# A change to a kernel

A Trainium2 kernel in raw Bass. Each change is traced through the code before it is run; then its result is given, and at the end why.

## The inputs

From the reference program:

~~~python
D_MODEL = 1024
BATCH = 1
SEQ = 256
DEPTH = 2
MEM_LEN = 256
EPS = 1e-6
SB_HEADS = 8
SB_HEAD_DIM = 64
SB_WIDTH = SB_HEADS * SB_HEAD_DIM
SB_BLOCK = 128
GLA_HEADS = 4
GLA_DK = 64
GLA_DV = 128
GLA_KW = GLA_HEADS * GLA_DK
GLA_VW = GLA_HEADS * GLA_DV
GLA_GATE_RANK = 16
GLA_GATE_TAU = 16.0
GLA_CHUNK = 64
CA_HEADS = 4
CA_HEAD_DIM = 128
CA_WIDTH = CA_HEADS * CA_HEAD_DIM
N_BRANCH = 3
IN_SPLITS = (SB_WIDTH, SB_WIDTH, SB_WIDTH, GLA_KW, GLA_KW, GLA_VW, GLA_GATE_RANK, GLA_VW, CA_WIDTH, N_BRANCH * D_MODEL)
IN_WIDTH = 3 * SB_WIDTH + 2 * GLA_KW + 2 * GLA_VW + GLA_GATE_RANK + CA_WIDTH + N_BRANCH * D_MODEL
D_FF = 2816
N_EXPERTS = 8
TOP_K = 2
D_FF_EXPERT = 3584
N_DENSE = (DEPTH + 1) // 2
N_MOE = DEPTH // 2
kernel_name = 'hybrid_sb_gla_memxattn_moe_trunk'
_drawn_inputs = setup_inputs
def setup_inputs(seed: int = 0) -> dict:
    key = jax.random.key(seed)
    ks = jax.random.split(key, 24)
    f32 = jnp.float32
    L = DEPTH
    def nrm(k, shape, fan_in):
        return jax.random.normal(k, shape, f32) * (fan_in ** -0.5)
    def gain(k, shape):
        return 1.0 + 0.1 * jax.random.normal(k, shape, f32)
    return {
        'x': jax.random.normal(ks[0], (BATCH, SEQ, D_MODEL), f32),
        'mem': jax.random.normal(ks[1], (BATCH, MEM_LEN, D_MODEL), f32),
        'mix_norm_g': gain(ks[2], (L, D_MODEL)),
        'w_in': nrm(ks[3], (L, D_MODEL, IN_WIDTH), D_MODEL),
        'sb_q_g': gain(ks[4], (L, SB_HEAD_DIM)),
        'sb_k_g': gain(ks[5], (L, SB_HEAD_DIM)),
        'gla_a_up': nrm(ks[6], (L, GLA_GATE_RANK, GLA_KW), GLA_GATE_RANK),
        'gla_a_b': 0.1 * jax.random.normal(ks[7], (L, GLA_KW), f32),
        'gla_o_g': gain(ks[8], (L, GLA_DV)),
        'ca_q_g': gain(ks[9], (L, CA_HEAD_DIM)),
        'ca_k_g': gain(ks[10], (L, CA_HEAD_DIM)),
        'mem_norm_g': gain(ks[11], (L, D_MODEL)),
        'w_mem_kv': nrm(ks[12], (L, D_MODEL, 2 * CA_WIDTH), D_MODEL),
        'w_br_sb': nrm(ks[13], (L, SB_WIDTH, D_MODEL), SB_WIDTH),
        'w_br_gla': nrm(ks[14], (L, GLA_VW, D_MODEL), GLA_VW),
        'w_br_ca': nrm(ks[15], (L, CA_WIDTH, D_MODEL), CA_WIDTH),
        'w_out': nrm(ks[16], (L, D_MODEL, D_MODEL), D_MODEL),
        'ffn_norm_g': gain(ks[17], (L, D_MODEL)),
        'ff_w_gate_up': nrm(ks[18], (N_DENSE, D_MODEL, 2 * D_FF), D_MODEL),
        'ff_w_down': nrm(ks[19], (N_DENSE, D_FF, D_MODEL), D_FF),
        'moe_w_router': nrm(ks[20], (N_MOE, D_MODEL, N_EXPERTS), D_MODEL),
        'moe_w_gate_up': nrm(ks[21], (N_MOE, N_EXPERTS, D_MODEL, 2 * D_FF_EXPERT), D_MODEL),
        'moe_w_down': nrm(ks[22], (N_MOE, N_EXPERTS, D_FF_EXPERT, D_MODEL), D_FF_EXPERT),
    }
def setup_inputs(seed=0):
    import zlib
    import numpy as np
    out = dict(_drawn_inputs(seed))
    spreads = {}
    factors = {'ca_q_g': 2.844}
    for name, (base, spread) in spreads.items():
        noise = np.random.default_rng([zlib.crc32(name.encode()), seed]).standard_normal(out[name].shape)
        drawn = base * np.exp(spread * noise) if base else spread * noise
        out[name] = __import__('jax').numpy.asarray(drawn.astype(out[name].dtype))
    for name, factor in factors.items():
        out[name] = (out[name] * factor).astype(out[name].dtype)
    return out
~~~

## The kernel

This version passes the check below. Parts that the changes do not touch are left out, as marked.

~~~python
from contextlib import ExitStack
import concourse.bass as bass
from concourse import mybir
F32 = mybir.dt.float32
F32R = mybir.dt.float32r
I32 = mybir.dt.int32
U32 = mybir.dt.uint32
ALU = mybir.AluOpType
ACT = mybir.ActivationFunctionType
AX = mybir.AxisListType
P = 128
SEQ, DM, MEM = 256, 1024, 256
NT = SEQ // P
KT = DM // P
LAYERS = 2
EPS = 1e-6
BW = 512
SB_HEADS, SB_DH = 8, 64
GLA_HEADS, GLA_DK, GLA_DV, GLA_CHUNK, GATE_RANK, GATE_TAU = 4, 64, 128, 64, 16, 16.0
CA_HEADS, CA_DH = 4, 128
BRANCHES = 3
D_FF, EXPERTS, D_EXP = 2816, 8, 3584
# ... lines 23 to 30 left out
CA_DELAY = 4
GROUP = 4
EXP_SLAB = 2048
# ... lines 34 to 39 stand in the diff
FF_KT = 3 * BW // P
STEP = [(c, min(DM, D_EXP - c)) for c in range(0, D_EXP, DM)]
STEPS = len(STEP)
GU = [KT * 2 * w // EXP_SLAB for _, w in STEP]
DN = [w // P * DM // EXP_SLAB for _, w in STEP]
EXP_SLABS = sum(GU) + sum(DN)
SINGLE = SINGLE_SLOTS * EXP_SLABS
HT = DM // P
LANE, LANES = 32, 4
# ... lines 49 to 54 stand in the diff
    return slice(n, n + 1) if type(n) is int else bass.ds(n, 1)
def is_first(i):
    return type(i) is int and i == 0
WIDE_BLOCKS, FEW_BLOCKS = 3, 2
CAP, FEW = WIDE_BLOCKS * LANE, FEW_BLOCKS * LANE
BLOCKS_AT = (3, 2, 3, 2, 3, 3, 2)
FEW_SLOTS = EXPERTS - BLOCKS_AT.count(WIDE_BLOCKS)
RANK_OF_SLOT = (0, 1, 5, 2, 6, 7, 3, 4)
OVER = 6
SLOTS = EXPERTS + OVER
# ... lines 65 to 82 left out
def product_table(w_in, w_mem_kv, w_br, w_out, ff_gu, ff_down):
# ... lines 84 to 88 left out
        p.before = [q for q in table if q.banks & banks][-3:]
# ... lines 90 to 94 left out
    def cols(name, layer, w, c, width, lhs, taker, pair=None):
# ... lines 96 to 129 left out
def trunk(nc, x_in, mem_in, mix_norm_g, w_in, sb_q_g, sb_k_g, gla_a_up, gla_a_b, gla_o_g, ca_q_g,
# ... lines 131 to 135 left out
    PRE = len(flat)
# ... lines 137 to 139 left out
    with ExitStack() as ctx:
        def sb(name, shape, dt=F32):
            return ctx.enter_context(nc.sbuf_tensor(name, shape, dt))
        def sem(name):
            return ctx.enter_context(nc.semaphore(name))
# ... lines 145 to 152 left out
        ident = sb("ident", [P, P])
# ... lines 154 to 156 left out
        slot_i = sb("slot_i", [1, 1 + EXPERTS + OVER], I32)
        topu = sb("topu", [P, NT, EXPERTS], U32)
        route_w = sb("route_w", [P, KT, EXPERTS])
        hn = sb("hn", [P, NT, DM])
        with ExitStack() as trunk_only:
# ... lines 162 to 181 left out
            xt0 = early("xt0", [P, 2, KT, SEQ], F32R)
            tri = early("tri", [P, 2, P], F32R)
            a_up = early("a_up", [BIAS + 1, LAYERS, GLA_HEADS * GLA_DK])
            gaT = early("gaT", [BIAS + 1, SEQ])
            cum_tri = early("cum_tri", [P, P])
# ... lines 187 to 193 stand in the diff
        small = sb("small", [P, 768])
        exp_extra = sb("exp_extra", [P, EXP_SLAB])
        exp_slots = [exp_raw[:, n, :] for n in range(EXP_RAW)] + [exp_extra[:, :]]
        route_x = exp_raw[:, 19, :].rearrange("p (t k c) -> p t k c", t=NT, k=KT)
        xt1 = r1[:, 0:4096].rearrange("p (s k t) -> p s k t", s=2, k=KT)
# ... lines 199 to 230 left out
        E = EXPERTS
# ... lines 232 to 239 left out
        base = sm(288, OVER)
        pos, comb = sm(296, NT, E), sm(312, NT, E)
        ahead_of = sm(328, E, E)
# ... lines 243 to 248 stand in the diff
        raw_ready = [sem(f"raw_ready{i}") for i in range(RAW)]
        hi_ready, lo_ready, slab_used = sem("hi_ready"), sem("lo_ready"), sem("slab_used")
        taken = {"act": sem("act_took"), "dve": sem("dve_took"), "rows": sem("tile_took")}
        tile_done, left_done = sem("tile_done"), sem("left_done")
        side_ready, side_free = sem("side_ready"), sem("side_free")
        first_tile = [sem("mem_tile0_loaded"), sem("mem_tile1_loaded")]
        mem_reloaded, first_gain = sem("mem_reloaded"), sem("first_gain")
        x_loaded, gain_loaded, gains_loaded = (sem(n) for n in (
            "x_loaded", "gain_loaded", "gains_loaded"))
        consts = sem("consts")
        norm_sq, norm_ms, norm_rs, norm_done = (sem(f"norm_{n}") for n in ("sq", "ms", "rs", "done"))
        turn_ready, turn_hi, turn_lo = sem("turn_ready"), sem("turn_hi"), sem("turn_lo")
        head_ms, head_rs, head_scaled, head_done = (sem(f"head_{n}") for n in (
            "ms", "rs", "scaled", "done"))
        sb_sp, sb_uu, sb_um, sb_min, sb_exp, sb_wm, sb_hi, sb_tri, sb_u_hi, sb_u_lo = (
            sem(f"sb_{n}") for n in ("softplus", "u", "u_masked", "arg", "weight", "weight_masked",
                                     "hi", "tri", "u_hi", "u_lo"))
        gla_lg, gla_la, gla_exp, gla_dec, gla_sc, gla_zero, gla_mask, gla_state, \
            gla_o, gla_scaled, gla_hi = (sem(f"gla_{n}") for n in (
                "lg", "la", "exp", "dec", "scores", "zero", "masked", "states", "o",
                "scaled", "hi"))
        ca_max, ca_exp, ca_scaled, ca_pt, ca_ptv, ca_hi = (sem(f"ca_{n}") for n in (
            "max", "exp", "scaled", "pT_act", "pT_dve", "hi"))
        branch_lo = sem("branch_lo")
        merge_step = sem("merge_step")
        ff_h, ff_hi, ff_lo = (sem(f"ff_{n}") for n in ("h", "hi", "lo"))
        act_step, dve_step, pool_step = sem("act_step"), sem("dve_step"), sem("pool_step")
        r_const, r_assign, r_gap, r_wd, r_table = (sem(f"route_{n}") for n in (
            "consts", "assigned", "gap", "weights", "table"))
        route_loaded, route_h, route_turned, route_act, route_dve, route_logit, route_pos, \
# ... lines 279 to 286 stand in the diff
        stored, tail_scattered = sem("stored"), sem("tail_scattered")
        first_ready = [sem(f"first_ready{i}") for i in range(FIRST_RAW)]
        more_ready = [sem(f"more_ready{i}") for i in range(EXP_RAW // LOAD)]
        end_ready = [sem(f"end_ready{i}") for i in range(LOAD)]
        END = EXP_SLABS - LOAD
        def load_ready(i, j):
            if j % EXP_RAW == END % EXP_RAW:
                return i * 16
# ... lines 295 to 308 stand in the diff
            return lanes_wide(s) // LANE
        def gate_up(s, h, blocks):
            w = lanes_wide(s)
# ... lines 312 to 315 left out
        def lane(a, g):
            return a[g * LANE:(g + 1) * LANE]
# ... lines 318 to 328 left out
        def in_order(side_work, product, alone):
# ... lines 330 to 337 left out
            def finish(name=None):
                while waiting and (name is None or any(n == name for n, _ in waiting)):
# ... lines 340 to 402 left out
        LEFT_K, RIGHT_K = slice(0, KT // 2), slice(KT // 2, KT)
# ... lines 404 to 420 left out
        def hidden_tile(p):
            c = [q for q in table if q.name == "ff_up"].index(p)
            part = [x for x in FF_PARTS if FF_BLOCKS[c] in x][0]
            return (FF_BLOCKS[c][0] - part[0][0]) // P
        @block.sync
        def _(sp):
            sp.dma_start(hn[:, 0, :], memory_in[:, 0, :]).then_inc(first_tile[0], 16)
            sp.dma_start(gain[:, :], mem_norm_g[0].rearrange("(o d) -> o d", o=1)
                         .broadcast_to([P, DM])).then_inc(first_gain, 16)
            sp.dma_start(hn[:, 1, :], memory_in[:, 1, :]).then_inc(first_tile[1], 16)
# ... lines 431 to 433 left out
            def first_slabs():
                for j in (21, 0, 1, 2, 3, 4, 20, 5, 6, 7, 17, 18, 9, 10, 11, 12, 13, 14, 15, 8, 16, 19):
                    if j == 0:
                        sp.wait_ge(branch_lo, BRANCHES + 1)
                    elif j == 1:
                        sp.wait_ge(branch_lo, BRANCHES + 2)
                    elif j == 4:
                        sp.wait_ge(ca_max, LAYERS)
                    elif j == 20:
                        sp.wait_ge(slab_used, branch1.end)
                    elif j == 5:
                        sp.wait_ge(branch_lo, BRANCHES + 3)
                    elif j == 17:
                        sp.wait_ge(slab_used, last_gate.end)
                    elif j == 9:
                        sp.wait_ge(lo_ready, PRE)
                    elif j == 11:
                        sp.wait_ge(slab_used, PRE)
                    elif j == 8:
# ... lines 453 to 483 stand in the diff
            for s, src in enumerate(flat):
                if s == 2:
                    sp.dma_start(xs[:, :, :], tokens).then_inc(x_loaded, 16)
                if s == 8 * RAW:
                    sp.dma_start(route_w[:, :, :], moe_router[0].rearrange("(k p) n -> p k n", p=P))\
                        .then_inc(route_loaded, 16)
                if s >= RAW:
                    sp.wait_ge(lo_ready, s - RAW + 1)
# ... lines 492 to 494 left out
                sp.dma_start(dst, src).then_inc(raw_ready[s % RAW], 16)
# ... lines 496 to 499 left out
            for n in range(EXP_RAW // LOAD):
                sp.sem_inc(more_ready[n], load_ready(SINGLE_SLOTS, n * LOAD) - 16)
            for n in range(LOAD):
                sp.sem_inc(end_ready[n], SINGLE_SLOTS * 16)
            single_slabs(0, 0, range(FIRST_RAW, EXP_SLABS))
            sp.wait_ge(r_table, 1)
# ... lines 506 to 514 stand in the diff
                sp.wait_ge(added, slots * NT + (t + 1))
                sp.dma_start(result[:, t, :], xs[:, t, :]).then_inc(stored, 16)
            sp.wait_ge(stored, NT * 16)
        @block.gpsimd
        def _(pool):
            steps = 0
            def link(ins):
                nonlocal steps
                steps += 1
                ins.then_inc(pool_step, 1)
                pool.wait_ge(pool_step, steps)
            gain_order = [g[l] for l in range(LAYERS) for g in (mem_norm_g, mix_norm_g, ffn_norm_g)]
            def load_gain(k):
                pool.wait_ge(norm_done, NT * k)
                pool.dma_start(gain[:, :], gain_order[k].rearrange("(o d) -> o d", o=1)
                               .broadcast_to([P, DM])).then_inc(gain_loaded, 16)
# ... lines 531 to 591 left out
            def ffn_norm(l):
# ... lines 593 to 595 left out
                pool.dma_start(hn[:, :, :], memory_in).then_inc(mem_reloaded, 16)
# ... lines 597 to 615 left out
            def sb_work(l):
                for c in range(SB_HEADS // 2):
                    k = 4 * l + c
                    pool.wait_ge(sb_uu, k + 1)
                    link(pool.affine_select(out=sb_u[:, :, 0:P], in_=sb_u[:, :, 0:P],
                                            compare_op=ALU.is_gt, fill=0.0, base=0,
                                            pattern=[[0, 2], [1, P]], channel_multiplier=-1))
                    pool.affine_select(out=sb_u[:, :, SEQ:SEQ + P], in_=sb_u[:, :, SEQ:SEQ + P],
                                       compare_op=ALU.is_gt, fill=0.0, base=0,
                                       pattern=[[0, 2], [1, P]], channel_multiplier=-1)\
# ... lines 626 to 631 left out
                    link(pool.affine_select(out=sb_w[:, :, 0:P], in_=sb_w[:, :, 0:P],
                                            compare_op=ALU.is_gt, fill=0.0, base=0,
                                            pattern=[[0, 2], [1, P]], channel_multiplier=-1))
                    pool.affine_select(out=sb_w[:, :, SEQ:SEQ + P], in_=sb_w[:, :, SEQ:SEQ + P],
                                       compare_op=ALU.is_gt, fill=0.0, base=0,
                                       pattern=[[0, 2], [1, P]], channel_multiplier=-1)\
# ... lines 638 to 642 left out
            def gla_work(l):
# ... lines 644 to 652 left out
                pool.affine_select(out=scT, in_=scT, compare_op=ALU.is_ge, fill=0.0, base=0,
                                   pattern=[[0, 8], [1, P]], channel_multiplier=-1)\
# ... lines 655 to 678 left out
            link(pool.memset(ones[:, :], 1.0))
            link(pool.memset(utri[:, :], 1.0))
            link(pool.affine_select(out=utri[:, :], in_=utri[:, :], compare_op=ALU.is_gt, fill=0.0,
# ... lines 682 to 687 stand in the diff
                           allow_small_or_imprecise_dtypes=True))
            pool.iota(iota_e, pattern=[[1, E]], base=0, channel_multiplier=0,
                      allow_small_or_imprecise_dtypes=True).then_inc(r_const, 1)
            inverse_root()
        @block.scalar
        def _(act):
            steps = 0
            def link(ins):
                nonlocal steps
                steps += 1
                ins.then_inc(act_step, 1)
                act.wait_ge(act_step, steps)
            def split(s):
                act.wait_ge(raw_ready[s % RAW], 16 * (s // RAW + 1))
                if s >= SPLIT:
                    act.wait_ge(slab_used, s - SPLIT + 1)
# ... lines 704 to 707 left out
                act.activation(dst, raw, ACT.Copy).then_inc(hi_ready, 1)
# ... lines 709 to 724 left out
            def turned(dst, banks, t):
# ... lines 726 to 728 left out
                act.activation(dst[:, 0, :, t * P:(t + 1) * P],
                               banks[:, t * DM:(t + 1) * DM].rearrange("p (k t) -> p k t", k=KT),
                               ACT.Copy).then_inc(turn_hi, 1)
# ... lines 732 to 846 left out
            def sb_work(l):
                for c in range(SB_HEADS // 2):
                    k = 4 * l + c
                    exp_ln_table()
                    if k == 0:
                        act.wait_ge(consts, 2)
                        for n, a in enumerate((neg_tri, neg_one)):
                            act.activation(tri[:, n, :], a[:, :], ACT.Copy).then_inc(sb_tri, 1)
# ... lines 855 to 861 left out
                    act.activation(sb_parts[:, 0], sb_u, ACT.Copy).then_inc(sb_u_hi, 1)
# ... lines 863 to 871 left out
                    act.activation(ot[0][:, 0, c, :], ps[:, 0:SEQ], ACT.Copy).then_inc(sb_hi, 1)
                    yield
            def gla_work(l):
# ... lines 875 to 913 left out
                for t in range(NT):
                    act.activation(ot[1][:, 0, :, t * P:(t + 1) * P],
                                   ps[:, t * BW:(t + 1) * BW].rearrange("p (h t) -> p h t", h=4),
                                   ACT.Copy, scale=head_gains[:, l, 2:3]).then_inc(gla_hi, 1)
                yield
            def ca_work(l):
# ... lines 920 to 935 left out
                act.activation(pT[:, 0, :, :].rearrange("p h t -> p (h t)"), ps[:, 0:2 * BW],
                               ACT.Copy).then_inc(ca_pt, 1)
# ... lines 938 to 940 left out
                act.activation(ot[0][:, 0, :, :].rearrange("p h t -> p (h t)"), ps[:, 0:2 * BW],
                               ACT.Copy).then_inc(ca_hi, 1)
                yield
            blocks = 0
            def ff_work(width, k0):
# ... lines 946 to 949 left out
                for t in range(NT):
                    act.activation(ht[:, 0, k0:k0 + n, t * P:(t + 1) * P],
                                   ps[:, t * BW:t * BW + width].rearrange("p (k t) -> p k t", k=n),
                                   ACT.Copy).then_inc(ff_hi, 1)
                yield
            def side_work(p):
                l = p.layer
                for name in side_names(p):
                    yield name, (head_work() if name == "head" else sb_work(l) if name == "sb"
                                 else gla_work(l) if name == "gla" else ca_work(l) if name == "ca"
                                 else ff_work(p.width, hidden_tile(p)))
            in_order(side_work, product, {"start": start, "memory": memory, "x_norm": x_norm,
# ... lines 962 to 973 stand in the diff
            def output(n, blocks):
                act.wait_ge(slab_used, n * EXP_SLABS + PRE)
                act.activation(yf[:, 0, 0:blocks * OUT], ps[:, 0:blocks * OUT], ACT.Copy)\
                    .then_inc(y_hi, 1)
            def expert(i, blocks, blocks_ago, blocks_next):
# ... lines 979 to 981 left out
                for s in range(STEPS):
                    used += GU[s]
                    act.wait_ge(slab_used, used)
                    if s > 0 or not is_first(i):
# ... lines 986 to 999 stand in the diff
            for i in range(1, len(BLOCKS_AT)):
                expert(i, blocks_of(i), blocks_of(i - 1), blocks_of(i + 1))
            with act.Fori(len(BLOCKS_AT), slots) as i:
                expert(i, FEW_BLOCKS, FEW_BLOCKS, FEW_BLOCKS)
            act.wait_ge(slab_used, slots * EXP_SLABS + PRE)
# ... lines 1005 to 1007 left out
        def _(dve):
            steps = 0
            def link(ins):
                nonlocal steps
                steps += 1
                ins.then_inc(dve_step, 1)
                dve.wait_ge(dve_step, steps)
# ... lines 1015 to 1270 left out
            def gla_work(l):
# ... lines 1272 to 1330 left out
                for t in range(NT):
                    cols = slice(t * P, (t + 1) * P)
# ... lines 1333 to 1377 left out
            def ff_work(width, k0):
# ... lines 1379 to 1382 left out
                for t in range(NT):
                    cols = slice(t * P, (t + 1) * P)
# ... lines 1385 to 1412 left out
            both = [P, 2, NT, E]
# ... lines 1414 to 1422 left out
                                          in1=assign, op0=ALU.add, op1=ALU.mult))
            for t in range(NT):
                dve.tensor_scalar(sel[:, t, :], iota_c[:, 0:CAP], pos[:, t, 0:1], None,
# ... lines 1426 to 1437 stand in the diff
            def slot_tables():
                dve.sem_inc(added, NT)
                link(dve.memset(ozero, 0.0))
# ... lines 1441 to 1472 left out
                dve.tensor_copy(slot_i[0:1, :], slotf[0:1, :]).then_inc(r_table, 1)
# ... lines 1474 to 1489 left out
                for t in range(NT):
                    link(dve.tensor_tensor(mtmp, mk, pos[:, t:t + 1, :].broadcast_to(every_slot),
                                           ALU.mult))
                    link(dve.tensor_reduce(slot_pos[:, t, 0:SLOTS], mtmp, AX.X, ALU.add))
                    link(dve.tensor_tensor(slot_pos[:, t, E:SLOTS], slot_pos[:, t, E:SLOTS], base,
                                           ALU.subtract))
# ... lines 1496 to 1501 stand in the diff
                dve.wait_ge(scattered, i)
                for t in range(NT):
                    dve.scalar_tensor_tensor(out=xs_lane[:, t], in0=by_lane[:, :, t, :],
# ... lines 1505 to 1512 stand in the diff
            def output_lo(n, blocks):
                dve.wait_ge(y_hi, n)
                dve.tensor_tensor(yf[:, 1, 0:blocks * OUT], ps[:, 0:blocks * OUT],
                                  yf[:, 0, 0:blocks * OUT].bitcast(F32), ALU.subtract)\
                    .then_inc(y_ready, 1)
            def expert(i, blocks, blocks_ago, blocks_next):
# ... lines 1519 to 1521 left out
                for s in range(STEPS):
# ... lines 1523 to 1525 left out
                    dve.wait_ge(slab_used, used)
# ... lines 1527 to 1529 left out
                    dve.wait_ge(e_h, i * STEPS + (s + 1))
                    n = blocks * lanes_wide(s)
                    dve.transpose(hf[:, s % 2, 0:n], hs[:, 0:n]).then_inc(e_turned, 1)
# ... lines 1533 to 1541 stand in the diff
            for i in range(1, len(BLOCKS_AT)):
                expert(i, blocks_of(i), blocks_of(i - 1), blocks_of(i + 1))
            with dve.Fori(len(BLOCKS_AT), slots) as i:
                expert(i, FEW_BLOCKS, FEW_BLOCKS, FEW_BLOCKS)
# ... lines 1546 to 1554 left out
        def _(pe):
# ... lines 1556 to 1563 left out
            def turn_tokens(normed, banks, t, first=False):
                nonlocal norms, turns
                if banks is ps and t == 0:
                    enter()
                if normed:
                    norms += 1
                    pe.wait_ge(norm_done, norms)
                src = start_x[t] if first else hn[:, t, :]
                for k in range(KT):
                    ins = pe.transpose(banks[:, t * DM + k * P:t * DM + (k + 1) * P],
                                       src[:, k * P:(k + 1) * P], ident[:, :])
                ins.then_inc(turn_ready, 1)
                turns += 1
# ... lines 1577 to 1636 left out
            def product(p, side, finish):
# ... lines 1638 to 1643 left out
                def ready(tiles):
# ... lines 1645 to 1648 left out
                    for q in p.before:
                        both = q.banks & banks
# ... lines 1651 to 1750 left out
            def mm(dst, a, b, start, stop):
                return pe.matmul(dst, a, b, start=start, stop=stop, skip_group_check=True)
# ... lines 1753 to 1791 left out
            def gla_work(l):
# ... lines 1793 to 1821 left out
                for b in range(2):
                    for t in range(NT):
                        for h in range(2):
                            r = slice(h * GLA_DK, (h + 1) * GLA_DK)
                            cols = slice(t * P, (t + 1) * P)
                            at = (2 + h) * BW + (b * NT + t) * P
                            mm(ps[:, at:at + P], kiT[r, b, cols], qdT[r, b, cols],
                               b == 0 and t == 0, True)
                for c in range(3):
                    t, r = c // 2, slice((c % 2) * GLA_CHUNK, (c % 2 + 1) * GLA_CHUNK)
                    for b in range(2):
                        for h in range(2):
                            head = 2 * b + h
                            at = (c % 2) * BW + (c // 2) * 256 + b * GLA_DV
# ... lines 1836 to 1845 left out
                for b in range(2):
                    for t in range(NT):
                        for h in range(2):
                            head, at = 2 * b + h, h * BW + (b * NT + t) * P
                            mm(ps[:, at:at + P], scT[:, h * 4 + b * NT + t, :],
                               gv[:, t, head * GLA_DV:(head + 1) * GLA_DV], b == 0 and t == 0, False)
                for b in range(2):
                    for c in range(1, 4):
                        for h in range(2):
                            r = slice(h * GLA_DK, (h + 1) * GLA_DK)
                            o = slice((c % 2) * GLA_CHUNK, (c % 2 + 1) * GLA_CHUNK)
                            at = h * BW + (b * NT + c // 2) * P
# ... lines 1858 to 1872 left out
            def ca_work(l):
# ... lines 1874 to 1876 left out
                for t in range(NT):
                    for h in range(CA_HEADS):
                        at = (t * CA_HEADS + h) * MEM
# ... lines 1880 to 1889 left out
                for m in range(NT):
                    for t in range(NT):
                        for h in range(CA_HEADS):
                            at = m * 2 * BW + h * SEQ + t * P
# ... lines 1894 to 1933 left out
            mm(pa[:, BW + E:BW + 2 * E], ones[:, :], assign[:, 0, :], False, True)\
                .then_inc(route_pos, 1)
            mm(pa[:, 3 * BW:3 * BW + E], ones[:, :], assign[:, 0, :], True, False)
            mm(pa[:, 3 * BW:3 * BW + E], ones[:, :], assign[:, 1, :], False, True)\
# ... lines 1938 to 1951 stand in the diff
                pe.wait_ge(selt_ready, n)
                pe.wait_ge(y_ready, n)
                for t in range(NT):
                    for b in range(blocks):
                        for part in range(2):
# ... lines 1957 to 1964 left out
            def scatter_last(t, bank):
                for b in range(FEW_BLOCKS):
                    for g in range(LANES):
                        ins = mm(bank[:, g * BW:g * BW + OUT],
                                 lane(selT, g)[:, b, t * P:(t + 1) * P].bitcast(F32),
# ... lines 1970 to 1984 stand in the diff
                def gate_and_up(s, part):
                    nonlocal j
                    w = 2 * lanes_wide(s)
                    n = KT // GU[s]
                    for q in part:
# ... lines 1990 to 2002 stand in the diff
                        j += 1
                def down(s, part):
                    nonlocal j
# ... lines 2006 to 2008 left out
                    for q in part:
                        wait_slab(pe, i, j)
                        for kk in range(n):
                            k = q * n + kk
                            for b in range(blocks):
                                for g in range(LANES):
                                    c = kk * DM + g * OUT
                                    ins = mm(lane(ps, g)[:, b * OUT:(b + 1) * OUT],
                                             hf[:, s % 2, (b * chunks + k) * LANE:
                                                (b * chunks + k + 1) * LANE],
                                             exp_slots[place(i, j)][:, c:c + OUT],
                                             s == 0 and k == 0 and b * OUT % BW == 0,
# ... lines 2021 to 2038 stand in the diff
                    pe.wait_ge(e_h, i * STEPS + s)
                    gate_and_up(s, range(GU[s]))
                    if s < STEPS - 1:
                        down(s - 1, range(DN[s - 1]))
                half = DN[STEPS - 2] // 2
                down(STEPS - 2, range(half))
                pe.wait_ge(selt_ready, i + 1)
# ... lines 2046 to 2048 left out
            expert(0, blocks_of(0), 0, blocks_of(1))
            pe.wait_ge(r_table, 1)
            slots = pe.value_load(slot_i[0:1, 0:1], min_val=EXPERTS, max_val=SLOTS)
            for i in range(1, len(BLOCKS_AT)):
# ... lines 2053 to 2060 stand in the diff
                scatter_last(t, bank).then_inc(tail_scattered, 1)
_INS = ["x", "mem", "mix_norm_g", "w_in", "sb_q_g", "sb_k_g", "gla_a_up", "gla_a_b", "gla_o_g",
        "ca_q_g", "ca_k_g", "mem_norm_g", "w_mem_kv", "w_br_sb", "w_br_gla", "w_br_ca", "w_out",
        "ffn_norm_g", "ff_w_gate_up", "ff_w_down", "moe_w_router"]
def expert_slabs_in_order(gate_up, down):
# ... lines 2066 to 2068 left out
    def put(rows):
        nonlocal j
        n = rows.shape[1] * rows.shape[3] // EXP_SLAB
        slabs[:, j:j + n].reshape(EXPERTS, n, P, rows.shape[1] // n, rows.shape[3])[:] = \
            rows.reshape(EXPERTS, n, rows.shape[1] // n, P, rows.shape[3]).transpose(0, 1, 3, 2, 4)
# ... lines 2074 to 2080 stand in the diff
        c, w = STEP[s]
        rows = down[:, c:c + w].reshape(EXPERTS, LANES, w // P, LANE, DM)
        put(rows.transpose(0, 2, 1, 3, 4).reshape(EXPERTS, w // P, P, DM))
# ... lines 2084 to 2109 left out
~~~

## The check

Each version is built for the chip and then run in the instruction-level simulator with its race detector on. The run must end, and the outputs must be finite and agree with the reference within bounds. A version can fail by a data race, a semaphore race, a deadlock, NaN or inf, wrong values, a read of memory that it has not written, or a refusal by the build. The simulator fills memory that was never written with NaN and refuses most reads of bytes that still belong to an earlier tile.

## Change 1, to the kernel above

~~~diff
--- before.py
+++ after.py
@@ -34,6 +34,8 @@
 EXP_RAW, LOAD = 21, 3
 FIRST_RAW = EXP_RAW + 1
 SINGLE_SLOTS = 2
+TRIPLES = (6, 0, 1, 2, 3, 4, 5)
+PLACES = [LOAD * t + n for t in TRIPLES for n in range(LOAD)] + [EXP_RAW]
 DGE_SCRATCH = 4096
 FF_BLOCKS = [(c, min(BW, D_FF - c)) for c in range(0, D_FF, BW)]
 FF_PARTS = [FF_BLOCKS[:3], FF_BLOCKS[3:]]
@@ -49,6 +51,7 @@
 OUT = DM // LANES
 HT_END = STEP[-1][1] // P
 assert EXP_SLABS % EXP_RAW == 0 and EXP_RAW % LOAD == 0
+TURN = (EXP_RAW - SINGLE_SLOTS * EXP_SLABS) % FIRST_RAW
 def blocks_of(i):
     return BLOCKS_AT[i] if type(i) is int and i < len(BLOCKS_AT) else FEW_BLOCKS
 def column(n):
@@ -187,7 +190,7 @@
         exp_raw = sb("exp_raw", [P, EXP_RAW, EXP_SLAB])
         yf = sb("yf", [P, 2, WIDE_BLOCKS * OUT], F32R)
         hs = sb("hs", [P, WIDE_BLOCKS * STEP[0][1] // LANES])
-        xf = sb("xf", [P, KT, CAP])
+        xf = sb("xf", [P, WIDE_BLOCKS * OUT])
         hf = sb("hf", [P, 2, WIDE_BLOCKS * STEP[0][1] // LANES])
         sel = sb("sel", [P, NT, CAP])
         selT = sb("selT", [P, WIDE_BLOCKS, SEQ], F32R)
@@ -243,6 +246,7 @@
         slot_pos, slot_comb = sm(400, NT, SLOTS + 1), sm(432, NT, SLOTS + 1)
         before, excess, start_at = sm(464, E), sm(472, E), sm(480, E)
         mk, mtmp = sm(496, SLOTS, E), sm(608, SLOTS, E)
+        pos_now, row_no = small[:, 744:744 + NT], small[:, 748:748 + WIDE_BLOCKS]
         iota_e, rank_of_slot, order = sm(720, E), sm(728, E), sm(736, OVER)
         pa = ctx.enter_context(nc.psum_tensor("pa", [P, 4 * BW], F32))
         ps = ctx.enter_context(nc.psum_tensor("ps", [P, 4 * BW], F32))
@@ -279,8 +283,8 @@
             route_count = (sem(f"route_{n}") for n in (
                 "w_loaded", "h", "turned", "x_act", "x_dve", "logits", "positions", "counts"))
         sel_ready = sem("sel_ready")
-        gathered, x_act, x_dve, selt_turned, selt_ready = (sem(n) for n in (
-            "gathered", "x_act", "x_dve", "selt_turned", "selt_ready"))
+        gathered, x_ready, pos_ready, selt_turned, selt_ready = (sem(n) for n in (
+            "gathered", "x_ready", "pos_ready", "selt_turned", "selt_ready"))
         e_silu, e_h, e_turned, y_ready, scattered, added = (sem(n) for n in (
             "e_silu", "e_h", "e_turned", "y_ready", "scattered", "added"))
         y_hi, last_y = sem("y_hi"), sem("last_y")
@@ -295,14 +299,20 @@
             return i * (16 * EXP_SLABS // EXP_RAW) + 16 * (j // EXP_RAW)
         def place(i, j):
             n = i * EXP_SLABS + j if type(i) is int else SINGLE
-            return n % FIRST_RAW if n < SINGLE else j % EXP_RAW
+            return PLACES[(n + TURN) % FIRST_RAW if n < SINGLE else j % EXP_RAW]
         def wait_slab(pe, i, j):
             if type(i) is int and i * EXP_SLABS + j < SINGLE:
-                pe.wait_ge(first_ready[place(i, j)], 16 * ((i * EXP_SLABS + j) // FIRST_RAW + 1))
+                n = i * EXP_SLABS + j
+                pe.wait_ge(first_ready[n % FIRST_RAW], 16 * (n // FIRST_RAW + 1))
             elif j >= END:
                 pe.wait_ge(end_ready[j - END], i * 16 + 16)
             elif j % LOAD == 0:
                 pe.wait_ge(more_ready[j % EXP_RAW // LOAD], load_ready(i, j))
+        def token_banks(blocks):
+            return [range(b, min(b + 2, blocks)) for b in range(0, blocks, 2)]
+        def banks_before(i):
+            known = min(i, len(BLOCKS_AT)) if type(i) is int else len(BLOCKS_AT)
+            return sum(len(token_banks(b)) for b in BLOCKS_AT[:known]) + (i - known)
         def lanes_wide(s):
             return STEP[s][1] // LANES
         def hidden_chunks(s):
@@ -453,31 +463,27 @@
                         sp.wait_ge(norm_done, NT * 3 * LAYERS)
                     elif j == 19:
                         sp.wait_ge(route_logit, NT)
-                    sp.dma_start(exp_slots[j], moe_slabs[0, j // LOAD, :, j % LOAD, :])\
-                        .then_inc(first_ready[j], 16)
+                    n = (PLACES.index(j) - TURN) % FIRST_RAW
+                    sp.dma_start(exp_slots[j], moe_slabs[0, n // LOAD, :, n % LOAD, :])\
+                        .then_inc(first_ready[n], 16)
                     yield
             def single_slabs(e, i, js):
                 for j in js:
                     sp.wait_ge(slab_used, i * EXP_SLABS + (PRE + j + 1 - FIRST_RAW))
                     sp.dma_start(exp_slots[place(i, j)], moe_slabs[bass.ds(e, 1), j // LOAD, :, j % LOAD, :]
                                  .rearrange("e p n -> (e p) n"))\
-                        .then_inc(first_ready[place(i, j)], 16)
-            def last_holder(j):
-                return max(n for n in range(SINGLE) if n % FIRST_RAW == j)
+                        .then_inc(first_ready[(i * EXP_SLABS + j) % FIRST_RAW], 16)
             def expert_slabs(e, i):
                 for j in range(0, END, LOAD):
-                    if type(i) is int and j < EXP_RAW:
-                        sp.wait_ge(slab_used, PRE + 1 + max(last_holder(j + n) for n in range(LOAD)))
-                    else:
-                        sp.wait_ge(slab_used, i * EXP_SLABS + (PRE + j + LOAD - EXP_RAW))
-                    n = j % EXP_RAW
-                    sp.dma_start(exp_raw[:, n:n + LOAD, :].rearrange("p a n -> p (a n)"),
+                    sp.wait_ge(slab_used, i * EXP_SLABS + (PRE + j + LOAD - EXP_RAW))
+                    n, at = j % EXP_RAW, place(i, j)
+                    sp.dma_start(exp_raw[:, at:at + LOAD, :].rearrange("p a n -> p (a n)"),
                                  moe_slabs[bass.ds(e, 1), j // LOAD]
                                  .rearrange("e p a n -> (e p) (a n)"))\
                         .then_inc(more_ready[n // LOAD], 16)
                 for j in range(END, EXP_SLABS):
                     sp.wait_ge(slab_used, i * EXP_SLABS + (PRE + j + 1 - EXP_RAW))
-                    sp.dma_start(exp_slots[j % EXP_RAW], moe_slabs[bass.ds(e, 1), j // LOAD, :, j % LOAD, :]
+                    sp.dma_start(exp_slots[place(i, j)], moe_slabs[bass.ds(e, 1), j // LOAD, :, j % LOAD, :]
                                  .rearrange("e p n -> (e p) n"))\
                         .then_inc(end_ready[j - END], 16)
             first = first_slabs()
@@ -506,9 +512,7 @@
             slots = sp.value_load(slot_i[0:1, 0:1], min_val=EXPERTS, max_val=SLOTS)
             e = sp.value_load(slot_i[0:1, 2:3], min_val=0, max_val=EXPERTS - 1)
             single_slabs(e, 1, range(EXP_SLABS))
-            e = sp.value_load(slot_i[0:1, 3:4], min_val=0, max_val=EXPERTS - 1)
-            expert_slabs(e, SINGLE_SLOTS)
-            with sp.Fori(SINGLE_SLOTS + 1, slots) as i:
+            with sp.Fori(SINGLE_SLOTS, slots) as i:
                 e = sp.value_load(slot_i[0:1, bass.ds(i + 1, 1)], min_val=0, max_val=EXPERTS - 1)
                 expert_slabs(e, i)
             for t in range(NT):
@@ -682,6 +686,9 @@
                                     base=0, pattern=[[1, P]], channel_multiplier=-1))
             link(pool.iota(iota_c[:, :], pattern=[[1, P]], base=1, channel_multiplier=0,
                            allow_small_or_imprecise_dtypes=True))
+            for g in range(LANES):
+                link(pool.iota(lane(row_no, g), pattern=[[LANE, WIDE_BLOCKS]], base=1,
+                               channel_multiplier=1, allow_small_or_imprecise_dtypes=True))
             for n, r in enumerate(RANK_OF_SLOT):
                 link(pool.memset(rank_of_slot[:, n:n + 1], float(r)))
             link(pool.iota(order, pattern=[[1, OVER]], base=1, channel_multiplier=0,
@@ -962,12 +969,6 @@
                                           "x_turn": x_turn, "ffn_tokens": ffn_norm})
             act.wait_ge(taken["rows"], residual("out", LAYERS - 1, 1))
             square(xs, 1)
-            def tokens_left(n, blocks):
-                act.wait_ge(gathered, n)
-                act.activation(xf[:, LEFT_K, 0:blocks * LANE],
-                               ps[:, DM:DM + BW].rearrange("p (k c) -> p k c", c=P)
-                               [:, :, 0:blocks * LANE], ACT.Copy).then_inc(x_act, 1)
-            tokens_left(1, blocks_of(0))
             act.wait_ge(r_gap, 1)
             act.activation(wd, wd, ACT.Exp).then_inc(r_wd, 1)
             act.preload_act_table_set("silu_and_others")
@@ -986,14 +987,7 @@
                         act.wait_ge(e_turned, i * STEPS + s)
                     act.activation(hidden_rows(s, blocks), gate_up(s, 0, blocks), ACT.Silu)\
                         .then_inc(e_silu, 1)
-                    if s == 0:
-                        act.wait_ge(selt_turned, i + 1)
-                        act.activation(selT[:, 0:blocks, :],
-                                       ps[:, DM:DM + blocks * SEQ]
-                                       .rearrange("p (b c) -> p b c", c=SEQ), ACT.Copy)\
-                            .then_inc(selt_ready, 1)
                     used += DN[s - 1] if s > 0 else 0
-                tokens_left(2 * i + 3, blocks_next)
             expert(0, blocks_of(0), 0, blocks_of(1))
             act.wait_ge(r_table, 1)
             slots = act.value_load(slot_i[0:1, 0:1], min_val=EXPERTS, max_val=SLOTS)
@@ -1426,12 +1420,12 @@
                                   ALU.is_equal).then_inc(sel_ready, 1)
             dve.wait_ge(route_count, 1)
             link(dve.tensor_copy(count, pa[:, 3 * BW:3 * BW + E]))
-            def tokens_right(n, blocks):
-                dve.wait_ge(gathered, n)
-                dve.tensor_copy(xf[:, RIGHT_K, 0:blocks * LANE],
-                                ps[:, DM + BW:2 * DM].rearrange("p (k c) -> p k c", c=P)
-                                [:, :, 0:blocks * LANE]).then_inc(x_dve, 1)
-            tokens_right(2, blocks_of(0))
+            def turn_tokens(i, blocks):
+                for n, part in enumerate(token_banks(blocks)):
+                    cols = slice(part[0] * OUT, (part[-1] + 1) * OUT)
+                    dve.wait_ge(gathered, banks_before(i) + (n + 1))
+                    dve.transpose(xf[:, cols], ps[:, DM:2 * DM][:, cols]).then_inc(x_ready, 1)
+            turn_tokens(0, blocks_of(0))
             link(dve.memset(slot_pos, 0.0))
             link(dve.tensor_tensor(wd.unsqueeze(2), top[:, :, 1:2], top[:, :, 0:1], ALU.subtract))
             dve.tensor_tensor(wd, wd, nrstd[:, :], ALU.mult).then_inc(r_gap, 1)
@@ -1496,6 +1490,10 @@
                     link(dve.tensor_tensor(mtmp, mk, comb[:, t:t + 1, :].broadcast_to(every_slot),
                                            ALU.mult))
                     link(dve.tensor_reduce(slot_comb[:, t, 1:1 + SLOTS], mtmp, AX.X, ALU.add))
+                name_positions(0)
+            def name_positions(i):
+                dve.tensor_copy(pos_now.unsqueeze(2), slot_pos[:, :, column(i)])\
+                    .then_inc(pos_ready, 1)
             by_lane = ps[:, :].rearrange("p (g t c) -> p g t c", g=LANES, t=NT)
             xs_lane = xs[:, :, :].rearrange("p t (g c) -> p t g c", g=LANES)
             def add_slot(i):
@@ -1505,8 +1503,13 @@
                                              scalar=slot_comb[:, t, column(i)],
                                              in1=xs_lane[:, t], op0=ALU.mult, op1=ALU.add)\
                         .then_inc(added, 1)
-            def choose_next(i):
+            def choose(i, blocks):
                 dve.wait_ge(selt_turned, i + 1)
+                for b in range(blocks):
+                    ins = dve.tensor_scalar(selT[:, b, :], ps[:, DM:DM + SEQ], row_no[:, b:b + 1],
+                                            None, ALU.is_equal)
+                ins.then_inc(selt_ready, 1)
+                name_positions(i + 1)
                 for t in range(NT):
                     dve.tensor_scalar(sel[:, t, :], iota_c[:, 0:CAP], slot_pos[:, t, column(i + 1)],
                                       None, ALU.is_equal).then_inc(sel_ready, 1)
@@ -1533,9 +1536,9 @@
                     if s == 0:
                         if not is_first(i):
                             add_slot(i)
-                        choose_next(i)
+                        choose(i, blocks)
                     used += DN[s - 1] if s > 0 else 0
-                tokens_right(2 * i + 4, blocks_next)
+                turn_tokens(i + 1, blocks_next)
             expert(0, blocks_of(0), 0, blocks_of(1))
             dve.wait_ge(r_table, 1)
             slots = dve.value_load(slot_i[0:1, 0:1], min_val=EXPERTS, max_val=SLOTS)
@@ -1938,14 +1941,15 @@
                 .then_inc(route_count, 1)
             def gather(n, blocks):
                 pe.wait_ge(sel_ready, (n + 1) * NT)
-                for k in range(KT):
+                for b in range(blocks):
+                    at = DM + b * OUT
                     for t in range(NT):
                         for g in range(LANES):
-                            c = k * P + g * LANE
-                            ins = mm(lane(ps, g)[:, DM + k * P:DM + k * P + blocks * LANE],
-                                     hn[:, t, c:c + LANE], sel[:, t, 0:blocks * LANE],
-                                     k % 4 == 0 and t == 0, t == NT - 1)
-                    if k % 4 == 3:
+                            ins = mm(lane(ps, g)[:, at:at + OUT],
+                                     sel[:, t, b * LANE:(b + 1) * LANE],
+                                     hn[:, t, g * OUT:(g + 1) * OUT],
+                                     at % BW == 0 and t == 0, t == NT - 1)
+                    if b % 2 or b == blocks - 1:
                         ins.then_inc(gathered, 1)
             gather(0, blocks_of(0))
             def scatter_slot(n, blocks):
@@ -1970,15 +1974,13 @@
                                  lane(hs, g)[:, b * OUT:(b + 1) * OUT], b == 0,
                                  b == FEW_BLOCKS - 1)
                 return ins
-            def turn_choice(i, blocks):
+            def turn_choice(i):
                 if not is_first(i):
                     pe.wait_ge(added, i * NT + NT)
-                for b in range(blocks):
-                    for t in range(NT):
-                        for g in range(LANES):
-                            at = DM + b * SEQ + t * P
-                            ins = mm(lane(ps, g)[:, at:at + P], sel[:, t, b * LANE:(b + 1) * LANE],
-                                     ident[:, :], t == 0 and b % 2 == 0, True)
+                pe.wait_ge(pos_ready, i + 1)
+                for t in range(NT):
+                    ins = mm(ps[:, DM + t * P:DM + (t + 1) * P],
+                             pos_now[:, t:t + 1].broadcast_to([P, P]), ident[:, :], t == 0, True)
                 ins.then_inc(selt_turned, 1)
             def expert(i, blocks, blocks_ago, blocks_next):
                 j = 0
@@ -1990,13 +1992,11 @@
                         wait_slab(pe, i, j)
                         for kk in range(n):
                             k = q * n + kk
-                            if is_first(i) and (s, k) == (0, KT // 2):
-                                pe.wait_ge(x_dve, 1)
                             for b in range(blocks):
                                 for g in range(LANES):
                                     c = kk * LANES * w + g * w
                                     ins = mm(lane(pa, g)[:, b * BW:b * BW + w],
-                                             xf[:, k, b * LANE:(b + 1) * LANE],
+                                             xf[:, (b * KT + k) * LANE:(b * KT + k + 1) * LANE],
                                              exp_slots[place(i, j)][:, c:c + w],
                                              k == 0, k == KT - 1)
                         ins.then_inc(slab_used, 1)
@@ -2021,18 +2021,16 @@
                                              s == STEPS - 1 and k == HT_END - 1)
                         ins.then_inc(slab_used, 1)
                         j += 1
-                pe.wait_ge(x_act, i + 1)
-                if not is_first(i):
-                    pe.wait_ge(x_dve, i + 1)
+                pe.wait_ge(x_ready, banks_before(i + 1))
                 gate_and_up(0, range(GU[0]))
                 if is_first(i):
-                    turn_choice(i, blocks)
+                    turn_choice(i)
                 else:
                     scatter_slot(i, blocks_ago)
                 pe.wait_ge(e_h, i * STEPS + 1)
                 gate_and_up(1, range(2))
                 if not is_first(i):
-                    turn_choice(i, blocks)
+                    turn_choice(i)
                 gate_and_up(1, range(2, 8))
                 down(0, range(DN[0]))
                 for s in range(2, STEPS):
@@ -2053,8 +2051,7 @@
                 expert(i, blocks_of(i), blocks_of(i - 1), blocks_of(i + 1))
             with pe.Fori(len(BLOCKS_AT), slots) as i:
                 expert(i, FEW_BLOCKS, FEW_BLOCKS, FEW_BLOCKS)
-            pe.wait_ge(x_act, slots + 1)
-            pe.wait_ge(x_dve, slots + 1)
+            pe.wait_ge(x_ready, banks_before(slots + 1))
             pe.wait_ge(selt_ready, slots)
             pe.wait_ge(last_y, 1)
             for t, bank in enumerate((ps, pa)):
@@ -2074,7 +2071,8 @@
         j += n
     def gate_and_up(s):
         c, w = STEP[s]
-        both = gate_up.reshape(EXPERTS, KT, P, 2, D_EXP)[:, :, :, :, c:c + w]
+        both = gate_up.reshape(EXPERTS, LANES, KT, LANE, 2, D_EXP)[:, :, :, :, :, c:c + w]
+        both = both.transpose(0, 2, 1, 3, 4, 5)
         both = both.reshape(EXPERTS, KT, P, 2, LANES, w // LANES).transpose(0, 1, 2, 4, 3, 5)
         put(both.reshape(EXPERTS, KT, P, 2 * w))
     def rows_of_down(s):
~~~

### Trace

1. Hunks in diff order.
- `TRIPLES`, `PLACES`, `TURN`: the slab-to-slot map.
- `xf`: reshaped to `[P, WIDE_BLOCKS * OUT]`.
- `pos_now`, `row_no`: columns 744:746 and 748:751 of `small`.
- Semaphores: `x_act`, `x_dve` become `x_ready`, `pos_ready`.
- `place`, `wait_slab`, `token_banks`, `banks_before`: new index and count helpers.
- SP: `first_slabs`, `single_slabs`, `expert_slabs`, and a loop starting at slot 2.
- Pool: four iotas into `row_no`.
- ACT: `tokens_left` and the `selT` copy removed.
- DVE: `turn_tokens`, `name_positions`, `choose`.
- PE: `gather`, `turn_choice`, the `xf` index, `x_ready` waits.
- Host: row order of the gate/up weights.

2. Slot map. GU is 8, 8, 8, 4 and DN is 4, 4, 4, 2, so EXP_SLABS = 42, SINGLE = 84, END = 39. TURN = (21-84) % 22 = 3. PLACES is 18, 19, 20, 0..17, 21. For singles, n=0 gives place 0, n=17 gives 17, n=18 gives 21, n=19, 20, 21 give 18, 19, 20, and n=22 returns to 0. In `first_slabs`, place 21 inverts to n=18, 18 to 19, 19 to 20, 20 to 21. The inverse agrees, and the waits remain tied to the physical place.

3. Does the uniform wait of `expert_slabs` free the right places at slot 2? j=0 fills 18..20, last held by n=63, 64, 65. The wait is 84+PRE+3-21 = PRE+66, exactly after n=65. j=3 fills 0..2, held by n=66..68; the wait is PRE+69. j=18 fills 15..17, held by 81..83; the wait is PRE+84. At slot 3, j=0 follows slot 2's j=21..23: the wait is PRE+108 = PRE+84+24. The tail j=39 takes place 15 after j=18, with a wait 19 into the slot. All are exact.

4. Ready counts. PE and SP both index `first_ready` by n % 22. `more_ready[0]` starts at 64-16 = 48 and reaches 64 = `load_ready(2, 0)`; index 6 starts at 16 and reaches 32. A register `i` makes `place` use `j % EXP_RAW`, as do integers from 2 up. The loop from 2 loads `slot_i` at i+1 = 3, the removed explicit load. Slab traffic closes.

5. Gather. `mm(lane(ps, g)[:, at:at + OUT], sel[...32 columns...], hn[:, t, g * OUT:...])` has K=128, M=32, N=256. For b=0, 1, 2, `at` is 1024, 1280, 1536: banks 2, 2, 3. Start fires for b=0 and b=2 at t=0. Does b=1 without start add stale data? The b=0 start clears the entire bank for that quadrant and b=0 sets bits only on its own 256 columns, so b=1 overwrites at t=0 and adds at t=1. That follows the Trainium skill's PSUM page on zero regions.

6. Counts of `gathered`. Three blocks increment at b=1 and b=2; two blocks increment at b=1 only. `token_banks` gives 2 and 1. The seven known slots sum to 2+1+2+1+2+2+1 = 11. `banks_before(1)` = 2, `banks_before(7)` = 11, and a register i gives 11+(i-7). DVE runs `turn_tokens` for 0 and then for i+1, so the total is `banks_before(slots + 1)`, PE's last wait. These are integer-plus-register sums; the printed code already uses register products and sums on waits.

7. Layout. Partition 32g+r, column 256b+32k+a of PSUM holds row r, feature 256g+32k+a. Blockwise 32x32 transpose puts it at `xf[32g+a, 256b+32k+r]`. PE reads `(b * KT + k) * LANE`, which is 256b+32k. The host reshape into LANES, KT, LANE followed by `transpose(0, 2, 1, 3, 4, 5)` puts feature 256l+32k+a at k, partition 32l+a. They agree. `xf` stays 768 words per partition. The source is fp32 PSUM, one bank at a time, which VectorE may read, and the destination is SBUF.

8. Collisions around `turn_tokens`. DVE reads bank 2 while PE can write only bank 3 for b=2, or `down` in columns 0..767, banks 0 and 1. Overwriting of banks 2 and 3 by `scatter_slot` comes after the `x_ready` wait. Overwriting `xf` waits on `gathered`, which PE raises in issue order; the `gather(i+1)` call line is left out, but `selt_ready` is waited on after the last printed `gate_and_up`. For slot 0, `x_ready` >= 2 covers both banks, so the removed mid-step wait is unneeded.

9. `turn_choice`. The stationary operand is `pos_now[:, t:t+1].broadcast_to([P, P])` and the moving one is `ident`: output[m, n] = pos_now[n, t] on every row. Small integers times one and zeros are exact. Start at t=0 clears bank 2; t=1 overwrites columns 128..255. The zero step lies in the free dimension, leaving dim 0 legal.

10. `row_no`. Each lane gets 1 + p + 32b, p counted within the lane because the iota is issued once per lane. Comparison with the position yields what transposing `sel` gave, whose columns compare against `iota_c`, base 1. If iota counted absolute partitions, lanes 1..3 would be wrong; the Trainium skill does not say which, and the separate calls with one base fit only a relative count. The links put these writes before `r_const`. Columns 744..750 clear `order`, which ends at 742.

11. `pos_now` life. Who writes it before PE's first read? `name_positions(0)` closes `slot_tables` after linked writes of `slot_pos`, making `pos_ready` 1; PE waits for i+1 = 1. Could that deadlock? The call to `slot_tables` is left out, yet `choose(0)` needs its column 1, and its route matmuls are issued before `gather(0)`. Nothing printed makes it await a later PE step. The next overwrite follows `selt_turned` i+1, after PE's reads. Column 0 is expert 0, the same slot whose weights `slot_comb` column 1 supplies. The last copy reads column 14 at most, inside the 15 zeroed columns.

12. `selT` moved to DVE. Old readers are the scatters of the preceding slot, issued before `turn_choice(i)`, and PE matmuls complete in order. The increment sits on the last block's instruction on strict-FIFO DVE. `sel_ready` follows the comparisons, so the next gather cannot overwrite bank 2 early. For i >= 1 the `added` wait clears the scatter result first: at i=1 it is 2+2 = 4. At i=0 the `x_ready` wait does it.

13. Removed ACT work. `hs` writes still follow `slab_used`; `wd` follows `r_gap`; `yf` follows `slab_used` at n*42+PRE, after the earlier scatter. No ACT wait was the sole cover for another access. DVE and PE form no cycle: PE's scatter precedes `add_slot`, which precedes `turn_choice`, which precedes `choose`.

14. Weighing. No fault emerged. The riskiest new access is PE's read of `pos_now` against DVE's rewrite, closed by `pe.wait_ge(pos_ready, i + 1)` and `dve.wait_ge(selt_turned, i + 1)`. Residual doubt rests on iota numbering and unprinted call sites. The forecast is that the version passes.

Verdict before the run: it passes the check (chance of passing: 85 in 100).

### Result

The version passed the check. It also gave the right result on a Trainium2 chip.

## Why change 1 passed

A near version failed with a data race:

~~~text
PsumBankConflict: PSUM bank conflict (core 0): DVE READ(ps) and the earlier PE WRITE(ps) both use PSUM bank 6, partitions 0-31, and nothing orders them: the earlier instruction is PE instruction #3402 and engine DVE is only synchronized with PE instructions through #3397.
Prior Instruction I-8318 :  PE Matmult out=[dt.float32@ps_set+1280:[[2048, 32], [1, 256]]] in=[dt.float32@hn_set+1024:[[2048, 128], [1, 256]], dt.float32@sel_set+128:[[192, 128], [1, 32]]] start_tensor_calc=False stop_tensor_calc=True tile_size=(128, 32) tile_position=(0, 0) 
[cut]
~~~

From that version to this one (the hunks that bear on the fault; 2 others are left out):

~~~diff
--- before.py
+++ after.py
@@ -309,7 +309,9 @@
             elif j % LOAD == 0:
                 pe.wait_ge(more_ready[j % EXP_RAW // LOAD], load_ready(i, j))
-        def blocks_before(i):
+        def token_banks(blocks):
+            return [range(b, min(b + 2, blocks)) for b in range(0, blocks, 2)]
+        def banks_before(i):
             known = min(i, len(BLOCKS_AT)) if type(i) is int else len(BLOCKS_AT)
-            return sum(BLOCKS_AT[:known]) + (i - known) * FEW_BLOCKS
+            return sum(len(token_banks(b)) for b in BLOCKS_AT[:known]) + (i - known)
         def lanes_wide(s):
             return STEP[s][1] // LANES
@@ -1420,8 +1422,8 @@
             link(dve.tensor_copy(count, pa[:, 3 * BW:3 * BW + E]))
             def turn_tokens(i, blocks):
-                for b in range(blocks):
-                    dve.wait_ge(gathered, blocks_before(i) + (b + 1))
-                    dve.transpose(xf[:, b * OUT:(b + 1) * OUT],
-                                  ps[:, DM + b * OUT:DM + (b + 1) * OUT]).then_inc(x_ready, 1)
+                for n, part in enumerate(token_banks(blocks)):
+                    cols = slice(part[0] * OUT, (part[-1] + 1) * OUT)
+                    dve.wait_ge(gathered, banks_before(i) + (n + 1))
+                    dve.transpose(xf[:, cols], ps[:, DM:2 * DM][:, cols]).then_inc(x_ready, 1)
             turn_tokens(0, blocks_of(0))
             link(dve.memset(slot_pos, 0.0))
@@ -1948,5 +1950,6 @@
                                      hn[:, t, g * OUT:(g + 1) * OUT],
                                      at % BW == 0 and t == 0, t == NT - 1)
-                    ins.then_inc(gathered, 1)
+                    if b % 2 or b == blocks - 1:
+                        ins.then_inc(gathered, 1)
             gather(0, blocks_of(0))
             def scatter_slot(n, blocks):
~~~

The riskiest place is `ps` bank 2, which holds token blocks 0 and 1: at 1024 + 256b they start at 1024 and 1280, and block 2 starts at 1536 in the next bank. `gather` writes it on PE while `turn_tokens` reads it on DVE. The line that keeps it right is `if b % 2 or b == blocks - 1:` before `ins.then_inc(gathered, 1)`. The semaphore moves only when a bank is complete, and DVE waits for `banks_before(i) + (n + 1)` before it transposes that bank.

The near version incremented after every block and read each block at once. Its message fits: `ps_set+1280` is block 1, and `sel_set+128` is t=1, b=1 (96 + 32). With two t and four lanes, block 1 is eight matmuls. If #3397 closes block 0, t=1, g=0 is the fifth, #3402. DVE had waited only for block 0. The columns are disjoint, but the bank and partitions 0-31 are shared.

The deciding rule is the bank × quadrant rule of the Trainium skill's PSUM page, and the message enforces the same. That page says the chip raises an error on such a collision and that colliding reads mostly get wrong data. The near version on a chip: not run. With three blocks, DVE now reads bank 2 while what remains of `gather` writes only bank 3.

The trace in hindsight. The forecast was right. Steps 6 and 8 decided it: step 6 counted the increments at b=1 and b=2 for three blocks and at b=1 for two, and step 8 set DVE's read of bank 2 against PE's write of bank 3. Step 8 did not state that separate increments for blocks 0 and 1 would collide, though its numbers show it. The result settles the open doubt of step 10, whether the iota counts within each lane. Step 11 rested on the left-out call of `slot_tables`, step 8 partly on the left-out call of the next gather, and step 13 gave its claim about ACT's removed waits only in brief; the pass found no fault there.

To carry over. When a change lets VectorE drain PSUM piece by piece while TensorE still fills it, map each piece to its 2 KiB bank and check that the semaphore increment comes after the last write to that bank and its quadrants, even where the columns are disjoint.
